# A change to a kernel

A Trainium2 kernel in raw Bass for eight cores. Each change is traced through the code before it is run; then its result is given, and at the end why.

## The inputs

From the reference program:

~~~python
D_MODEL = 1024
BATCH = 8
SEQ = 4096
DEPTH = 2
N_EVEN = (DEPTH + 1) // 2
N_ODD = DEPTH // 2
D_A = D_MODEL // 2
CONV_WIDTH = 31
CONV_PAD = CONV_WIDTH // 2
N_POOL = 4
POOL_WINDOWS = (2, 4, 8, 16)
D_B = D_MODEL // 2
G_POOL = D_B // N_POOL
N_FOURIER = 4
D_C = D_MODEL // 2
H_C = D_C // N_FOURIER
N_SGU = 4
D_D = D_MODEL // 2
H_D = D_D // N_SGU
CHUNK = 128
D_IN_EVEN = 2 * D_A + D_B
D_IN_ODD = D_C + 2 * D_D
D_MIX = D_A + D_B
D_FF = ((8 * D_MODEL // 3 + 255) // 256) * 256
EPS = 1e-6
kernel_name = "hybrid_conv_pool_fourier_sgu_encoder"
def setup_inputs(seed: int = 0) -> dict:
    key = jax.random.key(seed)
    ks = jax.random.split(key, 24)
    f32 = jnp.float32
    nrm = lambda k, shape, scale: jax.random.normal(k, shape, f32) * scale
    return {
        'x': jax.random.normal(ks[0], (BATCH, SEQ, D_MODEL), f32),
        'mix_norm_g': 1.0 + nrm(ks[1], (DEPTH, D_MODEL), 0.02),
        'ffn_norm_g': 1.0 + nrm(ks[2], (DEPTH, D_MODEL), 0.02),
        'ev_w_in': nrm(ks[3], (N_EVEN, D_MODEL, D_IN_EVEN), D_MODEL ** -0.5),
        'ev_conv_w': nrm(ks[4], (N_EVEN, CONV_WIDTH, D_A), CONV_WIDTH ** -0.5),
        'ev_conv_b': nrm(ks[5], (N_EVEN, D_A), 0.02),
        'ev_ln_g': 1.0 + nrm(ks[6], (N_EVEN, D_A), 0.02),
        'ev_ln_b': nrm(ks[7], (N_EVEN, D_A), 0.02),
        'ev_pool_w': nrm(ks[8], (N_EVEN, N_POOL, G_POOL, G_POOL), G_POOL ** -0.5),
        'ev_pool_scale': 1.0 + nrm(ks[9], (N_EVEN, N_POOL, G_POOL), 0.02),
        'ev_w_out': nrm(ks[10], (N_EVEN, D_MIX, D_MODEL), D_MIX ** -0.5),
        'od_w_in': nrm(ks[11], (N_ODD, D_MODEL, D_IN_ODD), D_MODEL ** -0.5),
        'od_fourier_w': nrm(ks[12], (N_ODD, N_FOURIER, H_C, H_C), H_C ** -0.5),
        'od_v_ln_g': 1.0 + nrm(ks[13], (N_ODD, N_SGU, H_D), 0.02),
        'od_v_ln_b': nrm(ks[14], (N_ODD, N_SGU, H_D), 0.02),
        'od_spatial_w': nrm(ks[15], (N_ODD, N_SGU, CHUNK, CHUNK), CHUNK ** -0.5),
        'od_spatial_b': 1.0 + nrm(ks[16], (N_ODD, N_SGU, CHUNK), 0.02),
        'od_w_out': nrm(ks[17], (N_ODD, D_MIX, D_MODEL), D_MIX ** -0.5),
        'ffn_w_gate': nrm(ks[18], (DEPTH, D_MODEL, D_FF), D_MODEL ** -0.5),
        'ffn_w_up': nrm(ks[19], (DEPTH, D_MODEL, D_FF), D_MODEL ** -0.5),
        'ffn_w_down': nrm(ks[20], (DEPTH, D_FF, D_MODEL), D_FF ** -0.5),
        'final_norm_g': 1.0 + nrm(ks[21], (D_MODEL,), 0.02),
    }
~~~

## The kernel

This version passes the check below. Parts that the changes do not touch are left out, as marked.

~~~python
import numpy as np
from contextlib import ExitStack
import concourse.bass as bass
import concourse.mybir as mybir
from concourse.bass_utils import run_bass_kernel_spmd
F32 = mybir.dt.float32
BF16 = mybir.dt.bfloat16
AF = mybir.ActivationFunctionType
ALU = mybir.AluOpType
S = 4096
D = 1024
DFF = 2816
NT = S // 128
NJ = DFF // 128
EPS = 1e-6
KB = 1024
NSLOT = 4
# ... lines 18 to 22 left out
    def to(self, *key):
        self.n += self.step
        self.count[key] = self.n
        return self.sem, self.step
    def at(self, *key):
        return self.sem, (self.step if self.known is None else self.known[key])
# ... lines 29 to 33 left out
    def wait_ge(self, *events):
        for sem, n in events:
            if n and self.passed.get(id(sem), 0) < n:
                self.engine.wait_ge(sem, n)
                self.passed[id(sem)] = n
# ... lines 39 to 90 left out
def program(nc, known):
    T = {n: nc.dram_tensor(n, s, F32, kind="ExternalInput").ap() for n, s in IN_SHAPES.items()}
    out = nc.dram_tensor("out", [NT, 128, D], F32, kind="ExternalOutput").ap()
    xres = nc.dram_tensor("xres", [NT, 128, D], F32, kind="Internal").ap()
    xr1 = nc.dram_tensor("xr1", [NT, 128, D], F32, kind="Internal").ap()
# ... lines 96 to 101 stand in the diff
    hdr_ph = hdr.rearrange("(f t) (q p) d -> f p (t q) d", f=2, p=16)
    es = ExitStack()
    signals = {}
# ... lines 105 to 108 left out
    def landing(name, n=None):
        return signal(name, 16) if n is None else [signal("%s%d" % (name, i), 16) for i in range(n)]
    pe, act, dve, pool, sp = [Queue(e) for e in (nc.tensor, nc.scalar, nc.vector, nc.gpsimd, nc.sync)]
    base = (nc.sbuf_base + 31) // 32 * 32
    taken = [0]
    def tile(name, off, shape, dt):
        taken[0] += 1
        size = int(np.prod(shape)) * (2 if dt == BF16 else 4)
        assert base + off + size <= nc.sbuf_usable_end, name
        return nc.alloc_sbuf_tensor_at("%s_%d" % (name, taken[0]), [128] + list(shape), dt, offset=base + int(off),
                                       align_bytes=16)
    ps = es.enter_context(nc.psum_tensor("ps", [128, 8, 512], F32))
    flat = lambda b: ps[:, b:b + 2, :].rearrange("p b n -> p (b n)")
    BIG = tile("BIG", 0, [NT, 8, 128], BF16)
    sm0 = 206 * KB
    sm = sm0 + 608
# ... lines 125 to 138 left out
    hbe = tile("hb", 148 * KB, [3, D], BF16)
# ... lines 140 to 142 left out
    grow = tile("grow", 170 * KB, [D], F32)
    ones32 = tile("ones32", 174 * KB, [128], F32)
    brow = tile("brow", 205 * KB, [512], BF16)
    onesr = tile("onesr", sm + 224, [1], BF16)
    maskf = tile("mask", sm + 240, [8], BF16)
    pwT = tile("pwT", sm + 256, [4, 128], BF16)
# ... lines 149 to 154 left out
    W01 = tile("Wc", 96 * KB, [2, 4, 48, 8], BF16)
    W23 = tile("Wc", 108 * KB, [2, 4, 48, 8], BF16)
    Wc = [W01[:, 0], W01[:, 1], W23[:, 0], W23[:, 1]]
# ... lines 158 to 164 stand in the diff
    wo = [tile("w_out", 152 * KB, [8, D], BF16), tile("w_out", 168 * KB, [8, D], BF16)]
    wgu = [tile("wgu", 168 * KB, [NSLOT, 2, 8, 128], BF16), tile("wgu", 152 * KB, [NSLOT, 2, 8, 128], BF16)]
    xr = tile("xr", 184 * KB, [3, D], F32)
    xp = [tile("xp", 108 * KB, [2, D], F32), tile("xp", 72 * KB, [4, D], F32)]
    hbp = [tile("hbp", 96 * KB, [4, D], BF16), tile("hbp", 88 * KB, [4, D], BF16)]
    hbr = tile("hb", 196 * KB, [2, D], BF16)
    tmp = tile("tmp", 204 * KB, [512], F32)
    gT = tile("gT", 64 * KB, [NJ, 1024], BF16)
    wd = tile("wd", 108 * KB, [NJ, D], BF16)
# ... lines 174 to 181 stand in the diff
    second = {k: [tile("second", o + 7 * KB + 2 * KB * i, [512], F32) for i in range(2)] for k, o in spare.items()}
    fourth = {k: tile("fourth", o + 11 * KB, [512], F32) for k, o in spare.items()}
    h_last = tile("h_last", 166 * KB, [D], BF16)
    w_od = tile("w_in", 160 * KB, [3, 8, 512], BF16)
    hst = tile("hst", 64 * KB, [16, D], BF16)
# ... lines 187 to 205 left out
    bso = tile("bst", sm, [4, 4, 6], F32)
    mvo = tile("mv", sm + 384, [2, 4, 4, 2], F32)
    rso = tile("rs", sm + 640, [2, 4, 4], F32)
    x_ld, x_next, w_ld = landing("x_ld", 8), landing("x_next", 4), landing("w_ld", 6)
    grow_ld, ident_ld, wsh_ld, conv_ld, evec_ld = [landing(n) for n in ("grow_ld", "ident_ld", "wsh_ld", "conv_ld",
                                                                        "evec_ld")]
    pedge_ld, gbc_ld = landing("pedge_ld"), landing("gbc_ld")
# ... lines 213 to 218 stand in the diff
    four_ld, gate_ld, vln_ld, ctm_ld, gcs_ld = [landing(n) for n in ("four_ld", "gate_ld", "vln_ld", "ctm_ld", "gcs_ld")]
    c_st, last_st = landing("c_st", 4), landing("last_st", 2)
    warmed, gain, prod, trp, utp, gv, pqm, cvm, wfm, lnt, opm, gu, dn = [signal(n) for n in (
        "warmed", "gain", "prod", "trp", "utp", "gv", "pqm", "cvm", "wfm", "lnt", "opm", "gu", "dn")]
    cm, um, vm, svm, setm, f1m, fxm, fgm = [signal(n) for n in ("cm", "um", "vm", "svm", "setm", "f1m", "fxm", "fgm")]
    squares, copied, hT_act, uto, gsig, pqo, cvo, wfa, lno, lns, silu = [signal(n) for n in (
        "squares", "copied", "hT_act", "uto", "gsig", "pqo", "cvo", "wfa", "lno", "lns", "silu")]
    co, m3o, ug, vg, f_act = [signal(n) for n in ("co", "m3o", "ug", "vg", "f_act")]
    init, scaled, wsum, hsum, summed, hT_dve, umul, pooled, wgen, gscaled, wfv, bn, aggr, lnm, added, mul = [signal(n) for n in (
        "init", "scaled", "wsum", "hsum", "summed", "hT_dve", "umul", "pooled", "wgen", "gscaled", "wfv", "bn", "aggr", "lnm", "added", "mul")]
    sbr, vst, vag, vno, svo, f_dve = [signal(n) for n in ("sbr", "vst", "vag", "vno", "svo", "f_dve")]
# ... lines 230 to 245 left out
        return b
    def halves(o, i):
# ... lines 248 to 253 stand in the diff
    def quarter(rows_, q):
        return rows_.rearrange("(g p) (q n) -> q p g n", p=32, q=4)[q]
# ... lines 256 to 263 left out
    def h_stage(t):
        return h_last[:] if t == 15 else BIG[:, t + 1].rearrange("p k q -> p (k q)") if t < 15 else hst[:, t - 16]
# ... lines 266 to 278 left out
    def v_row(t):
        if t < 4:
            return vnl[:, t]
        if t < 8:
# ... lines 283 to 289 stand in the diff
        inside = {}
        order = [("op", t, ring[t % len(ring)]) for t in range(8)]
        n = 0
        for c in range(4):
            for kind, t0 in ((("op", 8 * c + 8),) if c < 3 else ()) + (("ff", 8 * c),):
                for t in range(t0, t0 + 8):
                    order.append((kind, t, n % 3))
                    n += 1
        for kind, t, s in order:
            row_slot[l, kind, t] = s
            row_before[l, kind, t] = inside.get(s)
            inside[s] = (kind, t)
    def row(l, kind, t):
        s = row_slot[l, kind, t]
        return xr[:, s] if s < 3 else xp[l][:, s - 3]
    def row_ld(l, kind, t):
        return rows[row_slot[l, kind, t]].at("ld", l, kind, t)
    def row_st(l, kind, t):
        return rows[row_slot[l, kind, t]].at("st", l, kind, t)
# ... lines 309 to 317 left out
    def slices(c):
        if c == 0:
            return [(j, 0) for j in range(4)] + [(j, 1) for j in range(4)] + [(j, h) for j in range(4, NJ) for h in (0, 1)]
        return [(j, h) for j in range(NJ) for h in (0, 1)]
# ... lines 322 to 335 left out
    def tensor_engine():
# ... lines 337 to 394 left out
        def fold(g):
            b = take(2, ("wf", g), wfa.at(g), wfv.at(g))
            pe.wait_ge(wo_ld[2 + g // 2].at(0), pooled.at("weights"))
# ... lines 398 to 400 left out
        def ln_transpose(n):
            t0, t1 = 2 * n, 2 * n + 2
            b = take(2, ("ln", n), lns.at(n))
            pe.wait_ge(lno.at(t1 - 1), ident_ld.at())
            for t in range(t0, t1):
                for c in range(4):
                    last = mm(ps[:, b + t - t0, c * 128:(c + 1) * 128], lhsT=columns(v_row(t), c),
                              rhs=ident[:], start=True, stop=True)
            last.then_inc(*lnt.to(n))
        def out_proj(l, t, part=None):
# ... lines 411 to 414 left out
            for nh in range(2):
                for kk in order if part is None else order[4 * part:4 * part + 4]:
                    pe.wait_ge(wo_ld[kk // 2].at(l))
                    if l == 0 and kk >= 4:
                        pe.wait_ge(wfa.at(kk - 4), wfv.at(kk - 4), pooled.at("done", t // 16))
                    elif l == 0:
                        pe.wait_ge(lns.at(t // 2))
                    elif kk >= 4:
                        pe.wait_ge(svo.at(t))
                    else:
                        pe.wait_ge(f_act.at("g", 3, 7), f_dve.at("g", 3, 6))
                    last = mm(ps[:, b + nh, :], lhsT=BIG[:, t, kk, :], rhs=wo[l][:, kk, nh * 512:(nh + 1) * 512],
                              start=kk == 4, stop=kk == 3)
                last.then_inc(*opm.to(l, t, part, nh))
        def gate_up(l, c, j, h):
            n = c * NJ + j
            t0 = c * 8 + h * 4
            for w in range(2):
                b = take(1, ("gu", l, n, h, w), (mul if w else silu).at(l, n, h))
                pe.wait_ge(wgu_ld[n % NSLOT].at(l, n), *[hT(l, t) for t in range(t0, t0 + 4)])
                for kk in range(8):
                    last = mm(ps[:, b, :], lhsT=wgu[l][:, n % NSLOT, w, kk, :], rhs=BIG[:, t0:t0 + 4, kk, :],
                              start=kk == 0, stop=kk == 7)
# ... lines 438 to 443 stand in the diff
        def product(l, c, j, name):
            n, t0 = c * NJ + j, c * 8
            w, s = {"P1": (0, None), "P2": (1, None), "P3": (2, 3), "P4": (4, None), "P5": (3, 0), "P6": (6, 1),
                    "P7": (5, 2)}[name]
            if name == "P1":
                bank(j % 2, ("Y", l, n), mul.at(l, n, 0))
                pe.wait_ge(wsl_ld[n % 3].at(l, n), *[hT(l, t) for t in range(t0, t0 + 8)])
                pe.wait_ge(hsum.at(l, c, 3))
            elif name == "P2":
                bank(4, ("X", l, n), summed.at(l, n, "gate 0"))
            elif name == "P7":
                bank(2 + j % 2, ("Z", l, n), summed.at(l, n, "gate 1"))
            elif name == "P6":
                pe.wait_ge(copied.at(l, n, "P1"))
            elif name == "P5":
                pe.wait_ge(copied.at(l, n, "P1 + P6"))
            elif name == "P3":
# ... lines 461 to 469 left out
            last.then_inc(*prod.to(l, n, name))
        def sevenths(l, c):
            for j in range(NJ):
# ... lines 473 to 479 left out
                if j:
                    product(l, c, j - 1, "P4")
# ... lines 482 to 486 left out
            down(l, c, 0, {10: "P3", 16: "P4"})
        def down(l, c, i, beside={}):
# ... lines 489 to 492 left out
            for nh in range(2):
                for j in js:
                    if nh == 0 and j in beside:
                        product(l, c, NJ - 1, beside[j])
                    pe.wait_ge(mul.at(l, c * NJ + j, i // 4), wd_ld[wd_group(l, j)].at(l))
                    last = mm(ps[:, b + nh, :], lhsT=gT[:, j, i * 128:(i + 1) * 128],
                              rhs=wd[:, j, nh * 512:(nh + 1) * 512], start=j == js[0], stop=j == js[-1])
# ... lines 500 to 506 stand in the diff
                    continue
                for j, h in slices(c):
                    if c == 0 and h == 0 and j < 4:
                        if j < 3:
                            to_channels((l, 5 + j), hb_op(l, 5 + j), hT(l, 5 + j))
                        elif l == 0:
# ... lines 513 to 515 left out
                    if l == 0 and c == 0 and h == 0 and j in (4, 6, 8, 10):
                        ln_transpose(2 + j // 2)
                    if h == 1:
                        for t in op_at(c, j, 1):
                            out_proj(l, t)
# ... lines 521 to 527 stand in the diff
            last = mm(ps[:, 6 + h, :], lhsT=ones32[0:1, :], rhs=grow[0:1, h * 512:(h + 1) * 512], start=True, stop=True)
        last.then_inc(*gain.to())
        tr_in(0)
# ... lines 531 to 648 left out
        def channels(h, pairs):
            for n in pairs:
                b = take(1, ("fx", h, n), f_emptied("x", h, n))
                pe.wait_ge(m3o.at(3), f_act.at("1", h, 7))
                if h:
                    pe.wait_ge(f_dve.at("1", h, 6))
# ... lines 655 to 719 left out
    def scalar_engine():
# ... lines 721 to 776 left out
        def ln_silu(n):
            b, t0, t1 = bank_of["ln", n], 2 * n, 2 * n + 2
            act.wait_ge(evec_ld.at(), pooled.at("done", 0), lnt.at(n))
            for c in range(4):
                last = activation(out=BIG[:, t0:t1, c, :],
                                  in_=ps[:, b:b + 2, c * 128:(c + 1) * 128], func=AF.Silu,
                                  scale=evec[:, 0, c:c + 1], bias=evec[:, 1, c:c + 1])
                if c == 3:
                    last.then_inc(*lns.to(n))
# ... lines 786 to 794 left out
        def square_ff(l, t):
# ... lines 796 to 798 left out
            elif t % 8 == 1 and t < 24:
                act.wait_ge(hT_dve.at(l, t + 14))
            elif l == 0:
                act.wait_ge(mix_st[t % 2].at(t - 2))
            square(("mix" if l == 0 else "fin", t), hbr[:, t % 2], row(l, "ff", t))
        def copy_out(l, c, j, name, o, *ready):
            n = c * NJ + j
            act.wait_ge(prod.at(l, n, {"P1": "P1", "P1 + P6": "P6", "P1 + P6 + P5": "P5"}[name]), *ready)
# ... lines 807 to 812 left out
        def sevenths(l, c):
            for j in range(NJ + 1):
                n = c * NJ + j
                if j:
# ... lines 817 to 835 stand in the diff
                    act.wait_ge(gu.at(l, n, h, 0), *tmp_free(l, n, h))
                    activation(out=tmp[:], in_=ps[:, bank_of["gu", l, n, h, 0], :],
                               func=AF.Silu).then_inc(*silu.to(l, n, h))
                    if l == 0 and c == 0 and h == 0 and j in (4, 6, 8, 10):
                        ln_silu(2 + j // 2)
# ... lines 841 to 848 left out
                                    ln_norm(8 + m)
                for i in range(11):
# ... lines 851 to 857 stand in the diff
            for c in range(4):
                for j, h in slices(c):
                    before[l, c * NJ + j, h] = prior
                    prior = (l, c * NJ + j, h)
        def tmp_free(l, n, h):
            return [mul.at(*before[l, n, h])] if before[l, n, h] else []
# ... lines 864 to 943 left out
        def u_out(tg, c):
            act.wait_ge(um.at(tg, c))
            if tg >= 3:
                act.wait_ge(svo.at(4 * tg - 9))
# ... lines 948 to 960 left out
        def positions_out(h, n):
            act.wait_ge(f1m.at(h, n))
            activation(out=A[:, :, 16 * n:16 * n + 16].rearrange("p r (i j) -> p i r j", i=4),
                       in_=ps[:, bank_of["f1", h, n], :].rearrange("p (i r j) -> p i r j", i=4, j=4),
                       func=AF.Copy).then_inc(*f_act.to("1", h, n))
        def channels_mixed(h, n):
            act.wait_ge(fxm.at(h, n))
            activation(out=Y[:, n], in_=ps[:, bank_of["fx", h, n], :].rearrange("p (b d) -> p b d", b=2),
                       func=AF.Copy).then_inc(*f_act.to("x", h, n))
        def twiddled(h, n):
            act.wait_ge(fgm.at(h, n))
            activation(out=BIG[:, :, h, :].rearrange("d t (a b) -> d t a b", b=32)[:, :, :, 4 * n:4 * n + 4],
                       in_=ps[:, bank_of["fg", h, n], :].rearrange("d (b t a) -> d t a b", b=4, a=4),
                       func=AF.Copy).then_inc(*f_act.to("g", h, n))
# ... lines 975 to 1028 left out
    def vector_engine():
# ... lines 1030 to 1042 left out
        def turn(key, t, stage, *ready):
            dve.wait_ge(*ready)
            nc.vector.transpose(out=turned(BIG[:, t, :, :]), in_=to_turn(stage)).then_inc(*hT_dve.to(*key))
# ... lines 1046 to 1060 left out
        def pool_unit(f, sl, g, step):
# ... lines 1062 to 1066 left out
            dve.wait_ge(pooled.now())
            if step == 0:
# ... lines 1069 to 1072 left out
                tt(out=s0[:, 0:15, ja:jb], in0=X(0, 15, qa, qb), in1=X(1, 16, qa, qb),
                   op=ALU.add).then_inc(*pooled.to(f, sl, g, "pairs"))
                n = 64 - ja + (1 if sl == 0 else 0)
                dve.wait_ge(pooled.now())
                tt(out=s0[:, 15, ja:ja + n], in0=line(X(15, 16, qa, qa + n)), in1=line(X(0, 1, qa + 1, qa + 1 + n)),
                   op=ALU.add).then_inc(*pooled.to(f, sl, g, "wrap"))
                if sl == 1 and f == 0:
                    r0 = BIG[:, 16:32, 4 + g, 0]
                    tt(out=s0[:, 0:6, 65], in0=r0[:, 0:6], in1=r0[:, 1:7],
                       op=ALU.add).then_inc(*pooled.to(f, sl, g, "right"))
                    tt(out=s0[:, 15:16, 64], in0=line(X(15, 16, 127, 128)), in1=r0[:, 0:1],
                       op=ALU.add).then_inc(*pooled.to(f, sl, g, "corner"))
                elif sl == 1:
                    memset(s0[:, 0:15, 65:66], 0.0).then_inc(*pooled.to(f, sl, g, "right"))
                    copy(out=s0[:, 15, 64:65], in_=line(X(15, 16, 127, 128))).then_inc(*pooled.to(f, sl, g, "corner"))
                if left is not None:
                    x0 = line(X(0, 1, q0, q0 + 1))
                    if isinstance(left, int):
                        memset(s0[:, 0:15, 0:1], 0.0).then_inc(*pooled.to(f, sl, g, "none"))
                        dve.wait_ge(pooled.now())
                        copy(out=s0[:, 15, 0:1], in_=x0).then_inc(*pooled.to(f, sl, g, "first"))
                    else:
                        memset(s0[:, 0:8, 0:1], 0.0).then_inc(*pooled.to(f, sl, g, "none"))
                        tt(out=s0[:, 8:15, 0], in0=left[:, 0:7], in1=left[:, 1:8],
                           op=ALU.add).then_inc(*pooled.to(f, sl, g, "halo"))
                        tt(out=s0[:, 15, 0:1], in0=left[:, 7:8], in1=x0,
                           op=ALU.add).then_inc(*pooled.to(f, sl, g, "first"))
            elif step <= g:
                a, o, sh = S[:, (step - 1) % 2], S[:, step % 2], 1 << step
                tt(out=o[:, 0:16 - sh, :], in0=a[:, 0:16 - sh, :], in1=a[:, sh:16, :],
                   op=ALU.add).then_inc(*pooled.to(f, sl, g, step, 0))
                tt(out=o[:, 16 - sh:16, 0:65], in0=a[:, 16 - sh:16, 0:65], in1=a[:, 0:sh, 1:66],
                   op=ALU.add).then_inc(*pooled.to(f, sl, g, step, 1))
            else:
# ... lines 1107 to 1110 left out
                if at_edge:
                    dve.wait_ge(pedge_ld.at(f))
                    tt(out=sub[:, 0:n], in0=S[:, g % 2, 16 - half:16, 0] if f == 0 else S[:, g % 2, 17 - w:16 - half, 64],
                       in1=rc, op=ALU.mult).then_inc(*pooled.to(f, sl, g, "edge mean"))
                    dve.wait_ge(pooled.now())
                    tt(out=sub[:, 0:n], in0=sub[:, 0:n], in1=BIG[:, top + e0:top + e1, 4 * hi + g, qe],
                       op=ALU.subtract).then_inc(*pooled.to(f, sl, g, "edge"))
                    dve.wait_ge(pooled.now())
                stt(out=BIG[:, top + half:top + 16, 4 + g, q0:q0 + 64], in0=a[:, 0:16 - half, 1:65], scalar=1.0 / w,
                    in1=X(half, 16, q0, q0 + 64), op0=ALU.mult,
                    op1=ALU.subtract).then_inc(*pooled.to(f, sl, g, "mean"))
                stt(out=BIG[:, top:top + half, 4 + g, q0:q0 + 64], in0=a[:, 16 - half:16, 0:64], scalar=1.0 / w,
                    in1=X(0, half, q0, q0 + 64), op0=ALU.mult,
                    op1=ALU.subtract).then_inc(*pooled.to(f, sl, g, "mean 0"))
                if at_edge:
                    dve.wait_ge(pooled.now())
                    copy(out=BIG[:, top + e0:top + e1, 4 + g, qe],
                         in_=sub[:, 0:n]).then_inc(*pooled.to(f, sl, g, "edge out"))
                if (sl, g) == (1, 3):
                    pooled.count["done", f] = pooled.n
        def pool_start(f):
# ... lines 1132 to 1134 left out
            for i in range(2):
                memset(S[:, i, :, 65:66], 0.0).then_inc(*pooled.to(f, "zero", i))
# ... lines 1137 to 1171 left out
        def add_op(l, t):
            b = bank_of["op", l, t]
            x = row(l, "op", t)
            dve.wait_ge(row_ld(l, "op", t), opm.at(l, t, 1 if l == 0 and t < 2 else None, 1))
# ... lines 1176 to 1184 left out
        def weight_sums(l, n):
            w = wgu[l][:, n % NSLOT]
            g0, g1, u0, u1 = w[:, 0, 0:4, :], w[:, 0, 4:8, :], w[:, 1, 0:4, :], w[:, 1, 4:8, :]
            dve.wait_ge(gu.at(l, n, 1, 1), parts_st[n % NSLOT].at(l, n))
            tt(out=g0, in0=u0, in1=g0, op=ALU.subtract).then_inc(*wsum.to(l, n, "T1"))
            tt(out=u0, in0=u1, in1=u0, op=ALU.subtract).then_inc(*wsum.to(l, n, "T3"))
            dve.wait_ge(wsum.at(l, n, "T3"))
            tt(out=u1, in0=u1, in1=g0, op=ALU.subtract).then_inc(*wsum.to(l, n, "T2"))
            dve.wait_ge(wsum.at(l, n, "T2"))
            tt(out=g1, in0=g1, in1=u1, op=ALU.subtract).then_inc(*wsum.to(l, n, "T4"))
        def activation_sums(l, c):
# ... lines 1196 to 1202 stand in the diff
            tt(out=s[1], in0=s[0], in1=part(0, 0), op=ALU.subtract).then_inc(*hsum.to(l, c, 1))
            dve.wait_ge(hsum.at(l, c, 1))
            tt(out=s[3], in0=part(0, 1), in1=s[1], op=ALU.subtract).then_inc(*hsum.to(l, c, 3))
        def add_half(l, t, nh):
            x = row(l, "op", t)[:, nh * 512:(nh + 1) * 512]
            dve.wait_ge(row_ld(l, "op", t), opm.at(l, t, None, nh))
            tt(out=x, in0=x, in1=ps[:, bank_of["op", l, t, nh], :], op=ALU.add).then_inc(*added.to(l, "op", t, nh))
            added.count[l, "op", t] = added.n
        def gate_or_up(l, c, j, name, o, ready, b):
            n = c * NJ + j
            dve.wait_ge(copied.at(l, n, ready), prod.at(l, n, b))
            tt(out=o, in0=o, in1=ps[:, bank_of["X" if b == "P2" else "Z", l, n], :],
               op=ALU.add).then_inc(*summed.to(l, n, name))
        def sevenths(l, c):
            for j in range(NJ + 1):
# ... lines 1218 to 1224 left out
                if j:
                    dve.wait_ge(silu.at(l, n - 1, 0), prod.at(l, n - 1, "P3"))
                    tt(out=gT[:, j - 1, 0:512], in0=first[l, c][(j - 1) % 2][:], in1=ps[:, bank_of["Y", l, n - 1], :],
                       op=ALU.mult).then_inc(*mul.to(l, n - 1, 0))
                    gate_or_up(l, c, j - 1, "gate 1", second[l, c][(j - 1) % 2][:], "P1 + P6", "P4")
                for t in op_at(c, j, 1) if j < NJ else []:
                    add_half(l, t, 1)
                if j:
                    dve.wait_ge(silu.at(l, n - 1, 1), summed.at(l, n - 1, "up 1"))
                    tt(out=gT[:, j - 1, 512:1024], in0=second[l, c][(j - 1) % 2][:], in1=fourth[l, c][:],
                       op=ALU.mult).then_inc(*mul.to(l, n - 1, 1))
# ... lines 1236 to 1242 left out
        def feed_forward(l):
            units = list(UNITS)
            def pool_next(n):
                for _ in range(n):
# ... lines 1247 to 1255 stand in the diff
                    if c == 0 and h == 0 and j == 3 and l == 0:
                        dve.wait_ge(gscaled.at(1), *gain_after[0])
# ... lines 1258 to 1262 left out
                    dve.wait_ge(silu.at(l, n, h), gu.at(l, n, h, 1))
                    tt(out=gT[:, j, h * 512:(h + 1) * 512], in0=tmp[:], in1=ps[:, bank_of["gu", l, n, h, 1], :],
                       op=ALU.mult).then_inc(*mul.to(l, n, h))
# ... lines 1266 to 1277 left out
                    if c == 0 and l == 0:
                        if j == 4:
                            for g in range(4):
                                copy(out=hx2[:, g, :], in_=BIG[:, 24:32, 4 + g, 63]).then_inc(*pooled.to(1, "halo", g))
# ... lines 1282 to 1284 left out
                        for m in range(4):
# ... lines 1286 to 1288 left out
                                ln_shift(8 + m)
                            if j == 2 * m + 1:
# ... lines 1291 to 1303 stand in the diff
                    if l == 1 and t == NT - 1:
                        break
# ... lines 1306 to 1340 left out
        for t in range(7, NT):
# ... lines 1342 to 1344 left out
            if t == 16:
                pool_start(0)
                for g in range(4):
                    dve.wait_ge(pqo.at(3, 3))
                    copy(out=hx[:, g, :], in_=BIG[:, 8:16, g, 127]).then_inc(*pooled.to(0, "halo", g))
# ... lines 1350 to 1354 left out
        for g in range(4):
            ts(out=pwT[:, g, :], in0=pwT[:, g, :], scalar1=evec[:, 2, g:g + 1], scalar2=None,
               op0=ALU.mult).then_inc(*pooled.to("weights", g))
# ... lines 1358 to 1407 left out
        def gated(t):
            tg, ti = divmod(t, 4)
            dve.wait_ge(svm.at(t), ug.at(tg, 3))
            tt(out=BIG[:, t, 4:8, :], in0=ps[:, bank_of["sv", t], :].rearrange("p (h q) -> p h q", h=4),
               in1=uT[:, tg % 3, :, ti * 128:(ti + 1) * 128], op=ALU.mult).then_inc(*svo.to(t))
# ... lines 1413 to 1418 left out
        def positions_out(h, n):
            dve.wait_ge(f1m.at(h, n))
            copy(out=A[:, :, 16 * n:16 * n + 16].rearrange("p r (i j) -> p i r j", i=4),
                 in_=ps[:, bank_of["f1", h, n], :].rearrange("p (i r j) -> p i r j", i=4,
                                                             j=4)).then_inc(*f_dve.to("1", h, n))
        def channels_mixed(h, n):
            dve.wait_ge(fxm.at(h, n))
            copy(out=Y[:, n], in_=ps[:, bank_of["fx", h, n], :].rearrange("p (b d) -> p b d",
                                                                         b=2)).then_inc(*f_dve.to("x", h, n))
        def twiddled(h, n):
            dve.wait_ge(fgm.at(h, n))
            copy(out=BIG[:, :, h, :].rearrange("d t (a b) -> d t a b", b=32)[:, :, :, 4 * n:4 * n + 4],
                 in_=ps[:, bank_of["fg", h, n], :].rearrange("d (b t a) -> d t a b", b=4,
                                                             a=4)).then_inc(*f_dve.to("g", h, n))
# ... lines 1433 to 1485 left out
    def gpsimd_engine():
        tt, dma = nc.gpsimd.tensor_tensor, nc.gpsimd.dma_start
# ... lines 1488 to 1493 left out
        def load_w(w, h):
            c0 = 256 * h
            dma(out=w_ev[:, w, :, c0:c0 + 256],
                in_=T["ev_w_in"][w].rearrange("k p n -> p k n")[:, :, c0:c0 + 256]).then_inc(*w_ld[2 * w + h].to("ev"))
        def load_x(t):
            dma(out=x_row(t), in_=T["x"][t]).then_inc(*x_sem(t).to(t))
        def load_w_out(l):
            for i in (4, 6, 0, 2):
                o, i_ = halves(wo[l][:, i:i + 2, :].rearrange("p k n -> p (k n)"),
                               T[("ev_w_out", "od_w_out")[l]][i:i + 2].rearrange("k b p n -> (k b) p n"))
                dma(out=o, in_=i_).then_inc(*wo_ld[i // 2].to(l))
        def ln_root(n):
# ... lines 1506 to 1509 left out
                pool.wait_ge(lno.at(LN_GROUPS[LN_BEFORE[n]][1] - 1))
            tt(out=o, in0=mv[:, n % 2, 0:m, 1], in1=cst2[:, 1, 0:m], op=ALU.add).then_inc(*lsum.to(n))
# ... lines 1512 to 1524 stand in the diff
                pool.wait_ge(fgm.at(3, 7))
# ... lines 1526 to 1542 stand in the diff
            if l == 0 and j >= 6:
                pool.wait_ge(lno.at(16 + j - 6))
            elif l == 0:
                pool.wait_ge(pooled.at("done", 1))
            elif 10 <= j < 18:
                pool.wait_ge(vnp.at(NT - 1))
            else:
                pool.wait_ge(fgm.at(3, 7))
            o, i = halves(wd[:, j, :], T["ffn_wd"][l, j])
            dma(out=o, in_=i).then_inc(*wd_ld[wd_group(l, j)].to(l))
# ... lines 1553 to 1561 stand in the diff
                    for n in wd_at(l, j) if c == 0 else []:
                        fetch_down(l, n)
                    if l == 0 and c == 0:
                        for m in range(4):
                            if j == 2 * m + 1:
# ... lines 1567 to 1575 stand in the diff
                    for i in range(3):
                        dma(out=w_od[:, i, :, :],
                            in_=T["od_w_in"][i].rearrange("k p n -> p k n")).then_inc(*w_ld[2 * i].to("od"))
                for t in range(c * 8, c * 8 + 8):
                    if l == 0 or t < NT - 1:
                        inverse_root(("mix" if l == 0 else "fin", t))
        nc.gpsimd.memset(cst2[:, 0, :], -0.5).then_inc(*consts.to("power"))
        nc.gpsimd.memset(cst2[:, 1, :], float(EPS)).then_inc(*consts.to("eps"))
        nc.gpsimd.memset(epsd[:], float(D * EPS)).then_inc(*consts.to("epsd"))
        dma(out=ident[:], in_=T["ident"]).then_inc(*ident_ld.to())
        for t in range(1, 4):
            load_x(t)
# ... lines 1588 to 1603 left out
        for t in range(7, NT):
            if t + 5 < NT:
                inverse_root(("in", t + 5))
            if t == 9:
                o, i = halves(wsh[:].rearrange("p a b -> p (a b)"), T["ev_conv"])
                dma(out=o, in_=i).then_inc(*wsh_ld.to())
            if t == 12:
                dma(out=maskf[:], in_=T["mask"]).then_inc(*conv_ld.to())
                dma(out=brow[0:1, :], in_=T["ev_conv_b"]).then_inc(*conv_ld.to())
                dma(out=pwT[:], in_=T["ev_pool_wT"]).then_inc(*conv_ld.to())
# ... lines 1614 to 1616 left out
        pool.wait_ge(pooled.at("done", 0), umul.at(NT - 1))
# ... lines 1618 to 1627 left out
        for o, n in ((cs128[:], "cs128"), (fw[:], "od_fourier_w"), (f32m[:], "f32m")):
            dma(out=o, in_=T[n]).then_inc(*four_ld.to())
        for o, n in ((swT[:], "od_spatial_wT"), (sel8[0:8, :], "sel8"), (sb8[0:8, :], "od_spatial_b"),
                     (blT[0:8, :], "od_vln_b")):
            dma(out=o, in_=T[n]).then_inc(*gate_ld.to())
# ... lines 1633 to 1645 left out
        for i in range(NT):
            if i in (16, 18):
                o, i_ = halves(gcs[:, (i - 16) // 2].rearrange("p a b -> p (a b)"), T["gcs"][(i - 16) // 2])
                dma(out=o, in_=i_).then_inc(*gcs_ld.to())
# ... lines 1650 to 1673 left out
    def sync_engine():
        dma = nc.sync.dma_start
        def load_x(t):
            if t >= 10:
                sp.wait_ge(w_ld[2 * WP].at("ev"), w_ld[2 * WP + 1].at("ev"))
            elif t >= 8:
                sp.wait_ge(w_ld[2 * WA + 1].at("ev"))
            if t >= 8:
                sp.wait_ge(scaled.at("in", t - 8 if t < 12 else t - 4))
            dma(out=x_row(t), in_=T["x"][t]).then_inc(*x_sem(t).to(t))
        def load_edge(f):
            if f:
                sp.wait_ge(gscaled.at("up"))
            dma(out=ptmp[f][1][:], in_=T["pedge"]).then_inc(*pedge_ld.to(f))
        def load_gain(i, t):
            dma(out=t[:], in_=T["norm_g"][i]).then_inc(*gbc_ld.to(i))
        def load_row(l, kind, t):
            slot, prior = row_slot[l, kind, t], row_before[l, kind, t]
            if prior:
                sp.wait_ge(row_st(l, *prior))
                if prior[0] == "op":
                    sp.wait_ge(scaled.at(l, prior[1]))
                elif l == 0:
                    sp.wait_ge(scaled.at("mix", prior[1]))
            if kind == "ff":
                sp.wait_ge(row_st(l, "op", t))
            elif l == 1:
                for i in range(15, -1, -1):
                    sp.wait_ge(row_st(0, "ff", t // 16 * 16 + i))
            src = (xres, xr1)[l] if kind == "ff" else (T["x"], xnat)[l]
            dma(out=row(l, kind, t), in_=src[t]).then_inc(*rows[slot].to("ld", l, kind, t))
        def store_op(l, t):
            sp.wait_ge(added.at(l, "op", t))
            dma(out=(xres, xr1)[l][t], in_=row(l, "op", t)).then_inc(*rows[row_slot[l, "op", t]].to("st", l, "op", t))
        def store_ff(l, t):
            r = rows[row_slot[l, "ff", t]]
            if l == 0:
                sp.wait_ge(added.at(0, "ff", t))
                dma(out=xnat_ph[t // 16, t % 16], in_=row(0, "ff", t)).then_inc(*r.to("st", 0, "ff", t))
            else:
                sp.wait_ge(scaled.at("fin", t))
                dma(out=out[t], in_=row(1, "ff", t)).then_inc(*r.to("st", 1, "ff", t))
        def store_h(t):
            sp.wait_ge(scaled.at("mix", t))
            dma(out=hdr_ph[t // 16, t % 16], in_=hbr[:, t % 2]).then_inc(*mix_st[t % 2].to(t))
        def quarter_h(t):
            for i in range(15, -1, -1):
                u = t // 16 * 16 + i
                sp.wait_ge(mix_st[u % 2].at(u))
            sp.wait_ge(mul.at(0, 3 * NJ - 1, 1), opm.at(0, NT - 1, None, 1), prod.at(0, 3 * NJ - 1, "P4"))
            if t >= 8:
                sp.wait_ge(h_quarters[t % 8].at(t - 8))
            if t >= 16:
                sp.wait_ge(dn.at(0, NT - 1, 1))
            for q in range(4):
                dma(out=quartered(h_stage(t)[32 * q:32 * q + 32]),
                    in_=quarter(hdr[t], q)).then_inc(*h_quarters[t % 8].to(t))
        def quarter_op(l, t):
            sp.wait_ge(op_spill.at(l, t))
            if t % 8:
                sp.wait_ge(hT_dve.at(l, t - 1))
            elif t > 8 and l == 0:
                sp.wait_ge(mix_st[1].at(t - 9))
            for q in range(4):
                dma(out=quartered(hbr[32 * q:32 * q + 32, 1]),
                    in_=quarter(hop[l, t], q)).then_inc(*op_quarters.to(l, t))
# ... lines 1740 to 1745 stand in the diff
            dma(out=wst[l, n % NJ][:, 0:2], in_=w[:, 0].rearrange("p (h k) q -> p h (k q)", h=2)).then_inc(
                *parts_st[s].to(l, n))
            dma(out=wst[l, n % NJ][:, 2], in_=w[:, 1, 4:8].rearrange("p k q -> p (k q)")).then_inc(*parts_st[s].to(l, n))
        def store_sums(l, n):
            w, s = wgu[l][:, n % NSLOT], n % NSLOT
            sp.wait_ge(wsum.at(l, n, "T4"))
            dma(out=wst[l, n % NJ][:, 3:7],
                in_=w.rearrange("p w (h k) q -> p (w h) (k q)", h=2)).then_inc(*sums_st[s].to(l, n))
# ... lines 1754 to 1763 stand in the diff
                        load_row(l, "op", t)
                    for t in op_at(c, j, 1):
# ... lines 1766 to 1769 left out
                        load_edge(1)
                    if l == 0 and c == 0 and j == 10:
# ... lines 1772 to 1779 stand in the diff
                    if i >= 3 and l == 0:
                        store_h(t - 3)
                    if 2 <= i < 10 and (l == 0 or t - 2 < NT - 1):
# ... lines 1783 to 1788 stand in the diff
            load_x(t)
        for t in range(7, NT):
# ... lines 1791 to 1794 left out
        sp.wait_ge(pqm.at(7, 3))
        load_gain(1, gbc1)
        for t in range(5):
            sp.wait_ge(cvm.at((9, 11, 11, 15, 15)[t], 1))
# ... lines 1799 to 1806 left out
        sp.wait_ge(*[c_st[i].at(28 + i) for i in range(4)])
        dma(out=ctm[:].rearrange("p g c -> p (g c)"),
            in_=cdr.rearrange("(p g) c -> p (g c)", g=32)).then_inc(*ctm_ld.to())
        sp.wait_ge(scaled.at("mix", NT - 1))
        load_gain(3, gbc3)
        sp.wait_ge(f1m.at(3, 7))
        for t in range(4):
            load_row(1, "op", t)
        sp.wait_ge(svo.at(NT - 1))
# ... lines 1816 to 1821 left out
        sp.wait_ge(gscaled.at(3))
        load_gain(4, gfin)
        feed_forward(1)
        sp.wait_ge(scaled.at("last", 0))
        dma(out=out[NT - 1][:, 0:512], in_=row(1, "ff", NT - 1)[:, 0:512]).then_inc(*last_st[0].to())
        sp.wait_ge(last_st[0].at(), *[row_st(1, "ff", t) for t in (NT - 4, NT - 3, NT - 2)])
# ... lines 1828 to 1843 left out
def prep_inputs(inputs):
# ... lines 1845 to 1859 left out
    gu = np.stack([wg, wu], axis=0).transpose(1, 4, 3, 0, 2, 5).reshape(2, NJ, 128, 4, 512)
# ... lines 1861 to 1898 left out
~~~

## The check

Each version is built for the chip and then run in the instruction-level simulator with its race detector on. The run must end, and the outputs must be finite and agree with the reference within bounds. A version can fail by a data race, a semaphore race, a deadlock, NaN or inf, wrong values, a read of memory that it has not written, or a refusal by the build. The simulator fills memory that was never written with NaN and refuses most reads of bytes that still belong to an earlier tile.

## Change 1, to the kernel above

~~~diff
--- before.py
+++ after.py
@@ -96,6 +96,7 @@
     xnat = nc.dram_tensor("xnat", [NT, 128, D], F32, kind="Internal").ap()
     hdr = nc.dram_tensor("hdr", [NT, 128, D], BF16, kind="Internal").ap()
     wst = nc.dram_tensor("wst", [2, NJ, 128, 7, 512], BF16, kind="Internal").ap()
+    parked = nc.dram_tensor("parked", [2, 128, 7, D], BF16, kind="Internal").ap()
     hop = nc.dram_tensor("hop", [2, NT, 128, D], BF16, kind="Internal").ap()
     cdr = nc.dram_tensor("cdr", [S, 512], BF16, kind="Internal").ap()
     xnat_ph = xnat.rearrange("(f t) (q p) d -> f p (t q) d", f=2, p=16)
@@ -158,7 +159,6 @@
     gbc1 = tile("gbc", 116 * KB, [D], F32)
     vnl = tile("vn", 104 * KB, [4, 512], BF16)
     vnh = tile("vnh", 196 * KB, [4, 512], BF16)
-    vn31 = tile("vn31", sm + 256, [512], BF16)
     bst = tile("bst", sm, [4, 6], F32)
     mv = tile("mv", sm + 96, [2, 4, 2], F32)
     rs = tile("rs", sm + 160, [2, 2, 4], F32)
@@ -174,8 +174,8 @@
     gbc2 = tile("gbc", 200 * KB, [D], F32)
     gbc3 = tile("gbc", 202 * KB, [D], F32)
     gfin = tile("gbc", 200 * KB, [D], F32)
-    hs = {c: tile("hs", 16 * KB * (c - 1), [4, 4, 512], BF16) for c in (2, 3)}
-    spare = {(l, c): (0, 152 * KB + 16 * KB * l)[c - 2] for l in range(2) for c in (2, 3)}
+    hs = {c: tile("hs", 16 * KB * (c - 1), [4, 4, 512], BF16) for c in (1, 2, 3)}
+    spare = {(l, c): (48 * KB, 0, 152 * KB + 16 * KB * l)[c - 1] for l in range(2) for c in (1, 2, 3)}
     w0 = (168 * KB, 152 * KB)
     wsl = {(l, c): [tile("wsl", o, [7, 4, 128], BF16) for o in (w0[l], w0[l] + 7 * KB, spare[l, c])] for l, c in spare}
     first = {(l, c): [tile("first", o, [512], F32) for o in (204 * KB, w0[l] + 14 * KB)] for l, c in spare}
@@ -213,6 +213,7 @@
     mix_st = landing("mix_st", 2)
     op_spill, op_quarters = landing("op_spill"), landing("op_quarters")
     parts_st, sums_st, wsl_ld = landing("parts_st", NSLOT), landing("sums_st", NSLOT), landing("wsl_ld", 3)
+    park_st, park_ld = landing("park_st"), landing("park_ld")
     wo_ld, wgu_ld, wd_ld = landing("wo_ld", 4), landing("wgu_ld", NSLOT), landing("wd_ld", 4)
     rows = landing("rows", 7)
     h_quarters = landing("h_quarters", 8)
@@ -248,6 +249,7 @@
         return o.rearrange("p (b n) -> p b n", n=512), i.rearrange("b p n -> p b n")
     WP, WA, WG = 0, 1, 2
     LN_GROUPS = [(2 * i, 2 * i + 2) for i in range(8)] + [(16, 20), (20, 24), (24, 28), (28, 32)]
+    LN_LATE = (12, 13, 14, 15, 8, 9, 10, 11)
     LN_BEFORE = {2: 0, 3: 1, 4: 2, 5: 3, 8: 4, 6: 8, 9: 5, 7: 9, 10: 6, 11: 7}
     GATES = [(0, 0), (1, 0), (2, 0), (3, 0), (0, 1), (1, 1), (2, 1), (3, 1), (4, 0), (4, 1)]
     sc = 1.0 / np.sqrt(4096.0 * 128.0)
@@ -283,7 +285,7 @@
             return vnh[:, t - 4]
         if t < 16:
             return vnl[:, t % 4]
-        return BIG[:, t + 1, 0:4, :].rearrange("p c q -> p (c q)") if t < NT - 1 else vn31[:]
+        return BIG[:, t, 0:4, :].rearrange("p c q -> p (c q)")
     row_slot, row_before = {}, {}
     for l in range(2):
         ring = [0, 1, 2, 3, 4] if l == 0 else [3, 4, 5, 6, 0, 1, 2]
@@ -438,6 +440,8 @@
                 last.then_inc(*gu.to(l, n, h, w))
         def half_out_proj(l, t, nh):
             o = bank(5, ("op", l, t, nh), added.at(l, "op", t, nh))
+            if 24 <= t < 31:
+                pe.wait_ge(park_ld.at(l))
             for kk in (4, 5, 6, 7, 0, 1, 2, 3):
                 last = mm(o, lhsT=BIG[:, t, kk, :], rhs=wo[l][:, kk, nh * 512:(nh + 1) * 512], start=kk == 4, stop=kk == 3)
             last.then_inc(*opm.to(l, t, None, nh))
@@ -500,7 +504,7 @@
                 last.then_inc(*dn.to(l, t, nh))
         def feed_forward(l):
             for c in range(4):
-                if c >= 2:
+                if c:
                     sevenths(l, c)
                     for i in range(1, 8):
                         down(l, c, i)
@@ -521,7 +525,7 @@
                 for i in range(8):
                     down(l, c, i)
                     if l == 0 and c == 0:
-                        ln_transpose(8 + i)
+                        ln_transpose(LN_LATE[i])
         warmup(12, 0)
         pe.wait_ge(init.at("ones32"), grow_ld.at())
         for h in range(2):
@@ -817,19 +821,20 @@
                     copy_out(l, c, j - 1, "P1 + P6 + P5", fourth[l, c][:], mul.at(l, n - 2, 1))
                 if j < NJ:
                     copy_out(l, c, j, "P1", first[l, c][j % 2][:],
-                             *([mul.at(l, n - 2, 0)] if j > 1 else [mul.at(l, n - 1 - j, 1), sums_st[3].at(l, 2 * NJ - 1)]))
+                             *([mul.at(l, n - 2, 0)] if j > 1 else [mul.at(l, n - 1 - j, 1), sums_st[3].at(l, NJ - 3)]))
                     silu_of(l, c, j, 0)
                     copy_out(l, c, j, "P1 + P6", second[l, c][j % 2][:],
-                             *([mul.at(l, n - 2, 1)] if j > 1 else [opm.at(l, NT - 1, None, 1)] if c == 3 else []))
+                             mul.at(l, n - 2, 1) if j > 1 else
+                             (park_st.at(l), prod.at(l, 2 * NJ - 1, "P4"), opm.at(l, NT - 1, None, 1))[c - 1])
                 if j:
                     silu_of(l, c, j - 1, 1)
                 for t in op_at(c, j, 1) if j < NJ else []:
                     square_op(l, t)
         def feed_forward(l):
             for c in range(4):
-                if c >= 2:
+                if c:
                     sevenths(l, c)
-                for j, h in slices(c) if c < 2 else []:
+                for j, h in slices(c) if c == 0 else []:
                     n = c * NJ + j
                     if c == 0 and h == 0 and j < 3:
                         channels_out((l, 5 + j), 5 + j)
@@ -851,7 +856,7 @@
                     if 2 <= i < 10 and not (l == 1 and c * 8 + i - 2 == NT - 1):
                         square_ff(l, c * 8 + i - 2)
                     if l == 0 and c == 0 and i < 8:
-                        ln_silu(8 + i)
+                        ln_silu(LN_LATE[i])
         before = {}
         prior = None
         for l in range(2):
@@ -1196,7 +1201,7 @@
             part = lambda h, k: BIG[:, 8 * c + 4 * h:8 * c + 4 * h + 4, 4 * k:4 * k + 4, :].rearrange("p t k q -> p k t q")
             s = [hs[c][:, i].rearrange("p k (t q) -> p k t q", t=4) for i in range(4)]
             dve.wait_ge(*[hT(l, t) for t in range(8 * c, 8 * c + 8)])
-            dve.wait_ge(*([gu.at(l, 2 * NJ - 1, 1, 1)] if c == 2 else [prod.at(l, 3 * NJ - 1, "P4")]))
+            dve.wait_ge(gu.at(l, NJ - 1, 1, 1) if c == 1 else prod.at(l, c * NJ - 1, "P4"))
             tt(out=s[0], in0=part(1, 0), in1=part(1, 1), op=ALU.add).then_inc(*hsum.to(l, c, 0))
             tt(out=s[2], in0=part(0, 0), in1=part(1, 0), op=ALU.subtract).then_inc(*hsum.to(l, c, 2))
             dve.wait_ge(hsum.at(l, c, 0))
@@ -1247,9 +1252,9 @@
                     if units:
                         pool_unit(1, *units.pop(0))
             for c in range(4):
-                if c >= 2:
+                if c:
                     sevenths(l, c)
-                for j, h in slices(c) if c < 2 else []:
+                for j, h in slices(c) if c == 0 else []:
                     n = c * NJ + j
                     if c == 0 and h == 0 and j == 0:
                         scale_op(l, 7)
@@ -1291,13 +1296,12 @@
                                 ln_stat(4 + m)
                             if j == 2 * m + 4:
                                 ln_stat(8 + m, 1)
-                    if c == 1:
-                        weight_sums(l, n)
+                    weight_sums(l, n)
                     if c == 0 and j == 14:
                         gain_scaled(2 if l == 0 else 4, gbc2 if l == 0 else gfin, (gbc2 if l == 0 else gfin)[:])
                 for t in op_at(c, NJ, 5):
                     turn_op(l, t)
-                if c in (1, 2):
+                if c < 3:
                     activation_sums(l, c + 1)
                 for i in range(8):
                     t = c * 8 + i
@@ -1512,13 +1516,11 @@
             pool.wait_ge(lsum.at(n))
             tt(out=o, in0=o, in1=cst2[:, 0, 0:m], op=ALU.pow).then_inc(*lroot.to(n))
         def fetch(l, n):
-            if n >= 2 * NJ:
+            if n >= NJ:
                 return
             s = n % NSLOT
-            if n >= NJ + NSLOT:
+            if n >= NSLOT:
                 pool.wait_ge(sums_st[s].at(l, n - NSLOT))
-            elif n >= NSLOT:
-                pool.wait_ge(gu.at(l, n - NSLOT, 1, 1))
             elif l == 0:
                 pool.wait_ge(cvm.at(2 * s + 1, 1))
             else:
@@ -1526,17 +1528,13 @@
             o, i = halves(wgu[l][:, s].rearrange("p a b c -> p (a b c)"), T["ffn_wgu"][l, n % NJ])
             dma(out=o, in_=i).then_inc(*wgu_ld[s].to(l, n))
         def fetch_sums(l, n):
-            if not 2 * NJ <= n < 4 * NJ:
-                return
             c, s = n // NJ, n % 3
-            if n < 2 * NJ + 3:
-                pool.wait_ge(*[sums_st[m % NSLOT].at(l, m) for m in range(2 * NJ - NSLOT, 2 * NJ)])
+            if n < NJ + 3:
+                pool.wait_ge(*[sums_st[m % NSLOT].at(l, m) for m in range(NJ - NSLOT, NJ)])
             else:
                 pool.wait_ge(prod.at(l, n - 3, "P4"))
-            if c == 3 and s == 2:
-                pool.wait_ge(opm.at(l, NT - 1, None, 1))
-            if n >= 2 * NJ + 3 and n < 2 * NJ + NJ:
-                pool.wait_ge(sums_st[(n - NJ) % NSLOT].at(l, n - NJ))
+            if s == 2:
+                pool.wait_ge((park_st.at(l), prod.at(l, 2 * NJ - 1, "P4"), opm.at(l, NT - 1, None, 1))[c - 1])
             dma(out=wsl[l, c][s][:].rearrange("p a k q -> p (a k q)"),
                 in_=wst[l, n % NJ].rearrange("p a n -> p (a n)")).then_inc(*wsl_ld[s].to(l, n))
         def fetch_down(l, j):
@@ -1553,9 +1551,9 @@
         def feed_forward(l):
             for c in range(4):
                 for j in range(NJ):
-                    if c < 2 and (c == 0 or j):
-                        fetch(l, c * NJ + j + NSLOT - c)
-                    elif c >= 2:
+                    if c == 0 and j:
+                        fetch(l, j + NSLOT - 1)
+                    elif c and j < NJ - 3:
                         fetch_sums(l, c * NJ + j + 3)
                     for t in op_at(c, j, 1):
                         inverse_root((l, t))
@@ -1567,9 +1565,8 @@
                                 ln_root(4 + m)
                             if j == 2 * m + 4:
                                 ln_root(8 + m)
-                if c == 1:
-                    for n in range(3):
-                        fetch_sums(l, 2 * NJ + n)
+                for n in range(3) if c < 3 else []:
+                    fetch_sums(l, (c + 1) * NJ + n)
                 if l == 0 and c == 3:
                     pool.wait_ge(prod.at(0, 4 * NJ - 1, "P4"), mul.at(0, 4 * NJ - 1, 1), opm.at(0, NT - 1, None, 1),
                                  hT_dve.at("mix", 15))
@@ -1740,6 +1737,16 @@
         def spill_op(l, t):
             sp.wait_ge(scaled.at(l, t))
             dma(out=hop[l, t], in_=hb_op(l, t)).then_inc(*op_spill.to(l, t))
+        def park(l):
+            if l == 0:
+                sp.wait_ge(*[lns.at(n) for n in LN_LATE[:4]])
+                sp.wait_ge(pooled.at("done", 1))
+            else:
+                sp.wait_ge(svo.at(NT - 1), f_act.at("g", 3, 7), f_dve.at("g", 3, 6))
+            dma(out=parked[l], in_=BIG[:, 24:31].rearrange("p t k q -> p t (k q)")).then_inc(*park_st.to(l))
+        def unpark(l):
+            sp.wait_ge(park_st.at(l), prod.at(l, 2 * NJ - 1, "P4"), mul.at(l, 2 * NJ - 1, 1))
+            dma(out=BIG[:, 24:31].rearrange("p t k q -> p t (k q)"), in_=parked[l]).then_inc(*park_ld.to(l))
         def store_parts(l, n):
             w, s = wgu[l][:, n % NSLOT], n % NSLOT
             sp.wait_ge(wgu_ld[s].at(l, n))
@@ -1754,10 +1761,12 @@
         def feed_forward(l):
             for c in range(4):
                 for j in range(NJ):
-                    if c == 1:
-                        store_parts(l, NJ + j)
+                    if c == 0:
+                        store_parts(l, j)
                         if j:
-                            store_sums(l, NJ + j - 1)
+                            store_sums(l, j - 1)
+                        if l == 1 and j == 0:
+                            park(1)
                     for t in op_at(c, j, 2):
                         spill_op(l, t)
                     for t in op_at(c, j, -2):
@@ -1772,8 +1781,10 @@
                         load_gain(2, gbc2)
                     if l == 0 and c == 3 and 1 <= j < 17:
                         quarter_h(j - 1)
+                if c == 0:
+                    store_sums(l, NJ - 1)
                 if c == 1:
-                    store_sums(l, 2 * NJ - 1)
+                    unpark(l)
                 load_row(l, "ff", c * 8)
                 for i in range(11):
                     t = c * 8 + i
@@ -1783,6 +1794,8 @@
                         store_ff(l, t - 2)
                     if 1 <= i < 8:
                         load_row(l, "ff", t)
+                    if l == 0 and c == 0 and i == 5:
+                        park(0)
         load_x(0)
         dma(out=grow[0:1, :], in_=T["norm_g"][0][0:1, :]).then_inc(*grow_ld.to())
         for t in range(8, 14):
~~~

### Trace

1. The hunks in order.
- `parked`, a DRAM tensor `[2,128,7,D]` BF16, is added.
- `vn31` is removed.
- `hs`, `spare`, `wsl`, `first`, `second` and `fourth` gain c = 1, with `hs[1]` at 0 KB and `spare[l,1]` at 48 KB.
- Semaphores `park_st` and `park_ld` are added.
- `LN_LATE` is added, and `v_row(t)` for t >= 16 becomes `BIG[:, t, 0:4]`.
- PE: `half_out_proj` waits `park_ld` for 24 <= t < 31, `sevenths` runs from c = 1, and `ln_transpose` follows `LN_LATE`.
- ACT: new waits guard `first` and `second`, `sevenths` runs from c = 1, and `ln_silu` follows `LN_LATE`.
- DVE: `weight_sums` moves to chunk 0, and `activation_sums` runs after c = 0, 1, 2.
- Pool: `fetch` stops at n = 22. `fetch_sums` serves c = 1..3, and the first three of the next chunk are fetched after each j loop.
- SP: `park` and `unpark` are added, the stores move to chunk 0, and `park(0)` comes at i == 5.

2. Addresses. One t of `BIG` is 8*128*2 = 2 KB, so t = 24..30 covers 48 to 62 KB. With `spare[l,1]` = 48 KB, the third `wsl` slot is 48 to 55 KB, `second` is 55 to 59 and `fourth` is 59 to 61. All of it lies inside the 14 KB that `park` saves. t = 31 (62 to 64 KB) is neither parked nor overlaid, which fits `24 <= t < 31`. `hs[1]` is 0 to 16 KB, the dead chunk 0 columns, and `dve.wait_ge(gu.at(l, NJ - 1, 1, 1) if c == 1 ...` waits for their last reader in `gate_up`.

3. Does the LN reordering clobber a row? `ln_silu(12)` writes `BIG` t = 24, 25. Under the old shift, `v_row(23)` would have been t = 24. It is now t = 23, so n = 12..15 destroy nothing that n = 8..11 need. Within one n, `ln_silu` waits `lnt.at(n)`, after both rows have been transposed. What else used `BIG[16,0:4]` when `ln_norm` writes it is in left-out lines.

4. Are the parked bytes final? `park(0)` waits `lns` for n = 12..15 and `pooled.at("done", 1)`, which cover kk 0..3 and 4..7. `park(1)` waits `svo.at(NT - 1)` and the last "g" events, as `out_proj` does.

5. Weight slots in chunk 0. `fetch(l, j + NSLOT - 1)` at j = 1 brings n = 4 and waits `sums_st[0].at(l, 0)`. SP issues that store in its j = 1 trip, after `store_parts(l, 1)`. A middle trip, j = 10, brings n = 13 and waits the sums of n = 9, stored in SP's trip 10. At j = 19..21, n is 22..24 and the call returns. ACT's `sums_st[3].at(l, NJ - 3)` names n = 19, and 19 % 4 = 3, the last user of slot 3. These agree. Waits in left-out lines of those loops cannot be judged.

6. Reads of `wst`. The removed wait on `sums_st[(n - NJ) % NSLOT]` must be replaced. `fetch_sums` for n = 22 waits the sums of m = 18, 19, 20, 21, one per slot. Each is the last cumulative count of its semaphore, so every earlier store on that slot has landed too. DVE waited `parts_st` before making each sum. The removal is covered.

7. Chunk changeover. `fetch_sums` after c = 0 takes n = 22, 23, 24 with s = 1, 2, 0. In c = 1, j = 0..18 takes n = 25..43. After c = 1 come n = 44, 45, 46 with s = 2, 0, 1, and s = 2 waits `prod.at(l, 2 * NJ - 1, "P4")`, which frees `hs[1]`. No trip is missing or doubled.

8. The wait for `park_st` itself. Can Pool meet it where it stands? After chunk 0's j loop, Pool runs `for n in range(3) if c < 3 else []: fetch_sums(l, (c + 1) * NJ + n)`. For l = 0 the second call is n = 23, and 23 % 3 = 2, so `if s == 2:` makes Pool wait `(park_st.at(l), ...)[0]`. Only after all three calls does Pool reach `for t in range(c * 8, c * 8 + 8): ... inverse_root(("mix" if l == 0 else "fin", t))`. Hence none of `("mix", 0)` to `("mix", 7)` has its root until `park(0)` has landed.

9. Where SP issues `park(0)`. In the tail of chunk 0, i runs 0..10. The body contains `if i >= 3 and l == 0: store_h(t - 3)`, and `if l == 0 and c == 0 and i == 5: park(0)` stands at its end. At i = 3, t = 3 and SP calls `store_h(0)`, whose first line is `sp.wait_ge(scaled.at("mix", 0))`. At i = 4 and i = 5 it waits `("mix", 1)` and `("mix", 2)` as well. `park(0)` is reached only after these three.

10. What raises `scaled("mix", 0)`? DVE's scaling lines are left out. The key ("mix", t) appears on ACT as `square(("mix" ...` and on Pool as `inverse_root(("mix" ...`: sum of squares, then root, then the scaled row that `store_h` writes from `hbr`. A row normalised by its RMS cannot be scaled before its root exists, and in the printed code Pool makes that root. So the circle is: Pool at n = 23 waits `park_st`; SP at i = 3 waits `scaled("mix", 0)`; that scaling waits Pool's `inverse_root(("mix", 0))`, queued behind the n = 23 fetch. Each engine has its own instruction stream, as the Trainium skill's architecture overview says, and a wait there holds what follows it. No second writer of `park_st` exists.

11. Does l = 1 close the same way? `park(1)` stands at c = 0, j = 0 on SP, ahead of every "fin" row, so Pool's wait at n = 23 is met there. The circle belongs to layer 0 alone, which runs first.

12. Other new places, briefly. `unpark` waits `prod(43, "P4")` and `mul(43, 1)`, which cover the last readers of `wsl`, `second` and `fourth`. It stands on SP before the "ff" loads of chunk 1, and P4 is issued inside `down(l, 1, 0, ...)`, whose printed waits are only on `mul` and `wd_ld`. For t = 16..23, `half_out_proj` has no `lns` wait of its own. PE's P6 waits `copied`, raised by ACT after all of `ln_silu`. The exact j of the first half projection is left out.

13. Weighing. The addresses, counts and slot turns agree. The one fault found lies on every schedule, because all three links are fixed program order: in layer 0's chunk 0 tail, Pool, SP and DVE should wait on each other and chunk 1 should never receive its second weight slab. The forecast is a hang, with only the unseen scaling lines as a reservation.

Verdict before the run: it deadlocks (chance of passing: 6 in 100).

### Result

The version deadlocked.

~~~text
DeadlockException: Deadlock detected!
simulate(): machine quiescent with 5 timeline(s) still parked — deadlock:
  Core 0: DVE waits for PL, PL waits for SP, SP waits for DVE.
  Core 0: DVE is stuck at I-18843 (EventSemaphore, just before kernel.py:1039): root (Sem242) is 48 and must be >= 49. PL I-22775 (TensorTensor, kernel.py:1497) would add 1, but comes 6 instructions after I-22769, where PL is stuck; 111 more instructions would add to it.
  Core 0: PL is stuck at I-22769 (EventSemaphore, just before kernel.py:1538): park_st (Sem140) is 0 and must be >= 16. SP I-24122 (DMACopy, kernel.py:1746) would add 16, but comes 25 instructions after I-24097, where SP is stuck; 1 more instruction would add to it.
  Core 0: SP is stuck at I-24097 (EventSemaphore, just before kernel.py:1715): scaled (Sem218) is 48 and must be >= 49. DVE I-18845 (TensorScalarPtr, kernel.py:1039) would add 1, but comes 2 instructions after I-18843, where DVE is stuck; 112 more instructions would add to it.
  Core 0: ACT is stuck at I-15285 (EventSemaphore, just before kernel.py:785): lnt (Sem189) is 10 and must be >= 11. PE I-3523 (Matmult, kernel.py:409) would add 1, but comes 9 instructions after I-3514, where PE is stuck; 5 more instructions would add to it.
  Core 0: PE is stuck at I-3514 (EventSemaphore, just before kernel.py:409): added (Sem231) is 17 and must be >= 18. DVE I-18848 (TensorTensor, kernel.py:1189) would add 1, but comes 5 instructions after I-18843, where DVE is stuck; 143 more instructions would add to it.
~~~

## Trying a fix

Steps 8 to 10 found this: PL stuck on park_st (0 of 16), SP on scaled (48 of 49), DVE on root (48 of 49). ACT's lnt wait leads through PE's added wait back to DVE, so parking earlier fails; Pool's tail roots must precede the fetches.

~~~diff
--- before.py
+++ after.py
@@ -1566,6 +1566,4 @@
                             if j == 2 * m + 4:
                                 ln_root(8 + m)
-                for n in range(3) if c < 3 else []:
-                    fetch_sums(l, (c + 1) * NJ + n)
                 if l == 0 and c == 3:
                     pool.wait_ge(prod.at(0, 4 * NJ - 1, "P4"), mul.at(0, 4 * NJ - 1, 1), opm.at(0, NT - 1, None, 1),
@@ -1577,4 +1575,6 @@
                     if l == 0 or t < NT - 1:
                         inverse_root(("mix" if l == 0 else "fin", t))
+                for n in range(3) if c < 3 else []:
+                    fetch_sums(l, (c + 1) * NJ + n)
         nc.gpsimd.memset(cst2[:, 0, :], -0.5).then_inc(*consts.to("power"))
         nc.gpsimd.memset(cst2[:, 1, :], float(EPS)).then_inc(*consts.to("eps"))
~~~

Pool now makes the eight tail roots before any wait on park_st, so store_h(0) to store_h(2) and the late ln_silu calls can finish and SP reaches park(0). No tail root needs the next chunk's slabs, and counts keep their order. The remaining risk is a fault that the hang hid in the first run of sevenths for chunk 1: the half projections of t = 16 to 23, or the overlays and their restore. Chance of passing: 77 in 100.

The patched version passed the check.

The run confirms that the circle is gone and that no second fault shows in the simulator; the patched version was not run on a chip. The patch cures the fault but orders more than needed. "Pool's tail roots must precede the fetches" is too wide: only n = 23 waits `park_st`. Fetches 22 and 24, and those after chunks 1 and 2, lose their place ahead of the roots. Moving n = 23 alone behind the roots would also open the circle by the printed order (inferred).

## Why change 1 failed

The deciding rule comes from the Trainium skill's architecture overview: each engine has its own instruction stream, and streams meet only through semaphores. A wait therefore also holds everything behind it in its queue.

Before the change there was no `park_st`. The slab fetches after a j loop stood only behind chunk 1, and waited for `sums_st`, which SP raises without needing the tail's roots. A chip would hang too, since the waits are real instructions (not run).

The trace in hindsight. Steps 8 to 10 decided it. One sentence of step 10 is false: "No second writer of `park_st` exists." `park(1)` raises `park_st` as well, and the message counts it as "1 more instruction". It stands later in SP's queue, behind the same stuck wait, so the circle holds.

Step 10 inferred, without seeing the left-out lines, that DVE's scaling waits for Pool's root. The message settles it: DVE stands on `root`, ahead of the instruction that would raise `scaled`.

The doubts of steps 3, 5 and 12 rested on lines not printed. The patched version, which differs only in the Pool queue, passed the check; it shows no fault there in the simulator.

To carry over. When a change makes one queue wait for a new DMA, list what the issuing queue waits for up to that DMA, follow each wait through the other queues, and check that none of them depends on something further down the waiting queue.
